# A change to a kernel

A Trainium2 kernel in raw Bass. Each change is traced through the code before it is run; then its result is given, and at the end why.

## The inputs

From the reference program:

~~~python
D_MODEL = 1024
BATCH = 1
SEQ = 512
DEPTH = 2
DEC_BATCH = 8
DEC_SEQ = 4
PAST_LEN = 4096
PAGE_SIZE = 128
POOL_WIDTH = 256
POOL_WINDOWS = (2, 4, 8, 16)
POOL_GROUPS = 4
POOL_GROUP_DIM = POOL_WIDTH // POOL_GROUPS
POOL_HIST = max(POOL_WINDOWS) - 1
CONV_WIDTH = 256
CONV_K = 31
CONV_HIST = CONV_K - 1
N_HEADS = 8
QK_NOPE = 64
QK_ROPE = 32
V_HEAD = 64
Q_LORA = 192
KV_LORA = 128
ROPE_BASE = 10000.0
Q_BLOCK = 128
SCONV_WIDTH = 256
SCONV_K = 3
SCONV_HIST = SCONV_K - 1
N_BRANCH = 4
IN_COLS = POOL_WIDTH + 2 * CONV_WIDTH + Q_LORA + KV_LORA + QK_ROPE + 3 * SCONV_WIDTH + N_BRANCH * D_MODEL
N_GROUPS = 4
EXPERTS_PER_GROUP = 4
N_EXPERTS = N_GROUPS * EXPERTS_PER_GROUP
TOP_K = 2
D_FF_EXPERT = 256
ALPHA = (2 * DEPTH) ** 0.25
BETA = (8 * DEPTH) ** -0.25
LN_EPS = 1e-5
RMS_EPS = 1e-6
kernel_name = 'hybrid_pool_conv_mla_shortconv_hmoe_step'
~~~

The reference program's inputs, by name, type and shape:

~~~text
x_prompt: float32 [1, 512, 1024]
x_sample: float32 [8, 4, 1024]
cache_ckv: float32 [2, 320, 128, 128]
cache_krope: float32 [2, 320, 128, 32]
state_pool: float32 [2, 8, 15, 256]
state_conv: float32 [2, 8, 30, 256]
state_sconv: float32 [2, 8, 2, 256]
page_table: int32 [8, 32]
ln1_g: float32 [2, 1024]
ln1_b: float32 [2, 1024]
ln2_g: float32 [2, 1024]
ln2_b: float32 [2, 1024]
w_in: float32 [2, 1024, 5984]
pool_w: float32 [2, 4, 64, 64]
pool_scale: float32 [2, 256]
conv_w: float32 [2, 31, 256]
conv_b: float32 [2, 256]
conv_ln_g: float32 [2, 256]
conv_ln_b: float32 [2, 256]
q_norm_g: float32 [2, 192]
kv_norm_g: float32 [2, 128]
w_uq: float32 [2, 192, 768]
w_uk: float32 [2, 128, 8, 64]
w_uv: float32 [2, 128, 8, 64]
sconv_w: float32 [2, 3, 256]
p_pool: float32 [2, 256, 1024]
p_conv: float32 [2, 256, 1024]
p_attn: float32 [2, 512, 1024]
p_sconv: float32 [2, 256, 1024]
w_o: float32 [2, 1024, 1024]
router_g: float32 [2, 1024, 4]
router_g_b: float32 [2, 4]
router_e: float32 [2, 1024, 16]
router_e_b: float32 [2, 16]
exp_w_gate: float32 [2, 16, 1024, 256]
exp_w_up: float32 [2, 16, 1024, 256]
exp_w_down: float32 [2, 16, 256, 1024]
~~~

## The kernel

This version passes the check below. Parts that the changes do not touch are left out, as marked.

~~~python
from contextlib import ExitStack
import concourse.bass as bass
from concourse import mybir
ALU = mybir.AluOpType
ACT = mybir.ActivationFunctionType
AX = mybir.AxisListType
F32 = mybir.dt.float32
I32 = mybir.dt.int32
P = 128
D = 1024
KD = D // P
SEQ = 512
DB = 8
DS = 4
HP = SEQ // 2
HS = DB * DS // 2
HN = HP + HS
N = 2 * HN
DEPTH = 2
PAGE = 128
NPAGE = 32
POOLW, POOLH = 256, 15
CONVW, CONVK, CONVH = 256, 31, 30
NH, NOPE, ROPE, VH = 8, 64, 32, 64
QL, KVL = 192, 128
SCW, SCK, SCH = 256, 3, 2
NB = 4
# ... lines 28 to 30 left out
SCALE = (NOPE + ROPE) ** -0.5
# ... lines 32 to 37 left out
SLOTS = 7
TAPS = CONVK + SCK
SLOT = 2048
LOADS = NPAGE // 8
PAIRS = LOADS // 2
# ... lines 43 to 48 left out
def columns4(t, block):
    return t[:, :, block // 2, (block % 2) * P:(block % 2 + 1) * P]
def due(k, sem, n):
    return sem, k.base.get(sem.num, 0) + n
class Chain:
    def __init__(self, k, engine, sem):
        self.k, self.engine, self.sem, self.n = k, engine, sem, 0
    def step(self, ins):
        ins.then_inc(self.sem, 1)
        self.n += 1
    def settle(self, behind=0):
        if self.n > behind:
            self.engine.wait_ge(*due(self.k, self.sem, self.n - behind))
# ... lines 62 to 66 left out
def fill(k, sp, pos, tiles, width, src):
    before = [p for p in range(pos) if p not in POS_SKIP]
    last = [n for n, p in enumerate(before) if p % SLOTS == pos % SLOTS]
    if last:
        sp.wait_ge(*due(k, k.w_free, last[-1] + 1))
    sp.dma_start(slot(k, pos, tiles, width), src).then_inc(k.w_in[pos % SLOTS], 16)
# ... lines 73 to 94 left out
def load_start(k):
    nc = k.nc
    @nc_block(nc)
    def _(block):
# ... lines 99 to 107 left out
        def _(act):
            act.dma_start(k.ident[:], k.d["c_ident"]).then_inc(k.z_out, 16)
            first_rows(k, act, 0)
            for dst, src in ((k.rot, k.d["c_rot"]), (k.sel, k.d["c_sel"]), (k.cos, k.d["c_cos"]), (k.sin, k.d["c_sin"]),
                             (k.pcnt, k.d["c_pcnt"]), (k.cmask, k.d["c_cmask"]), (k.nmask, k.d["c_nmask"]),
                             (k.row, k.d["c_row"])):
                act.dma_start(dst[:], src).then_inc(k.s_const, 16)
            pt = k.d["page_table"].rearrange("b n -> (b n)")[None, :]
            act.dma_start(k.pages[:], pt.broadcast_to([P, DB * NPAGE])).then_inc(k.s_const, 16)
# ... lines 117 to 161 left out
        def _(dve):
# ... lines 163 to 167 left out
            for h in range(2):
                dve.wait_ge(*due(k, k.s_xt, 9 + h))
                nc.vector.tensor_copy(k.xT[:, :, h, HP:HN],
                                      k.ps[:, h, 0:KD * HS].rearrange("p (f n) -> p f n", f=KD)).then_inc(k.s_xc, 1)
# ... lines 172 to 182 left out
def first_index(k, dve):
    nc = k.nc
    v = nc.vector
    ch = Chain(k, dve, k.s_idx)
    dve.wait_ge(*due(k, k.s_const, 16 * 10))
    quads = k.idxf.rearrange("p (n e) -> p n e", e=4)
    for q in range(8):
        pages = k.pages[:].rearrange("p (n q e) -> p n q e", q=8, e=4)[:, :, q, :]
# ... lines 191 to 198 left out
    diff, late, at = k.idxt[:, 0:24].rearrange("p (n e) -> p n e", e=3), k.idxt[:, 24:27], k.idxt[:, 27:32]
    page = quads[:, :, 0]
    for e in range(3):
        ch.step(v.tensor_scalar(late[:, e:e + 1], k.row[:, 0:1], 4.0 * (e + 1), None, ALU.is_ge))
    ch.step(v.tensor_tensor(diff, quads[:, :, 1:4], quads[:, :, 0:3], ALU.subtract))
    ch.settle()
    for e in range(3):
        ch.step(v.scalar_tensor_tensor(page, diff[:, :, e], late[:, e:e + 1], page, ALU.mult, ALU.add))
        ch.settle()
    ch.step(v.tensor_tensor(at[:, 0:1], late[:, 0:1], late[:, 1:2], ALU.add))
    ch.settle()
    ch.step(v.tensor_tensor(at[:, 1:2], at[:, 0:1], late[:, 2:3], ALU.add))
# ... lines 211 to 222 stand in the diff
    src = rows(k.d["w_in"], l, KD)
    if pos == POS_QK:
        both = slot(k, pos, KD, w + ROPE)
        sp.dma_start(both[:, :, 0:w], src[:, :, c:c + w]).then_inc(k.w_in[pos], 16)
        sp.dma_start(both[:, :, w:w + ROPE], src[:, :, C_KV + KVL:C_KV + KVL + ROPE]).then_inc(k.w_in[pos], 16)
    else:
        fill(k, sp, pos, KD, w, src[:, :, c:c + w])
# ... lines 230 to 234 left out
    for name, at, n in ROWS:
        queue.dma_start(k.prow[at:at + n, :], d[name][one].rearrange("a (c p) -> (a c) p", p=P)).then_inc(k.s_prm, 16)
    for at, lo, n, out in ((40, 0, P, 0), (41, P, QL - P, 0), (41, 0, 2 * P - QL, QL - P)):
# ... lines 238 to 249 left out
def project(k, l, n2):
    nc, d, ps = k.nc, k.d, k.ps
    @nc_block(nc)
    def _(block):
        @block.sync
        def _(sp):
# ... lines 256 to 261 left out
            for t, r in ((0, P), (1, QL - P)):
                src = d["w_uq"][one, t * P:t * P + r, :].rearrange("a p (h n) -> p (a h) n", h=NH)
                sp.dma_start(k.wuqn[0:r, t].rearrange("p (h n) -> p h n", h=NH), src[:, :, 0:NOPE]).then_inc(k.s_prm2, 16)
                sp.dma_start(k.wuqr[0:r, t].rearrange("p (h n) -> p h n", h=NH), src[:, :, NOPE:NOPE + ROPE]).then_inc(k.s_prm2, 16)
# ... lines 266 to 284 left out
        def _(act):
# ... lines 286 to 293 left out
            for u, (name, c, pos) in enumerate(A_UNITS):
# ... lines 295 to 297 left out
                src = ps[0:m, 2 * (n % 4):2 * (n % 4) + 2, 0:HN]
# ... lines 299 to 304 left out
                elif name == "qa":
# ... lines 306 to 310 left out
                    last = nc.scalar.activation(k.qa[0:r, c], src[0:r], ACT.Identity, scale=k.prm[0:r, 40 + c:41 + c])
                    if c == 1:
                        last = nc.scalar.copy(k.qa[r:m, c], src[r:m])
# ... lines 314 to 317 left out
                else:
                    dst = {"a": k.ga, "bg": k.dd, "cg": k.cg, "hh": k.hh}[name]
# ... lines 320 to 344 left out
        def _(pe):
# ... lines 346 to 385 left out
            for s in range(2):
                for h in range(2):
                    for c in range(2):
                        t = nc.tensor.transpose(ps[0:HS, 4 + s, h * 256 + c * P:h * 256 + (c + 1) * P], k.kcat[:, s, c, h, :], k.ident[:])
            t.then_inc(k.a_mm, 1)
            pe.wait_ge(*due(k, k.a_evac, 16))
            for h in range(2):
                for c in range(2):
                    t = nc.tensor.transpose(ps[0:HS, 6, h * 256 + c * P:h * 256 + (c + 1) * P], k.kcat[:, 2, c, h, :], k.ident[:])
            t.then_inc(k.a_mm, 1)
        @block.vector
        def _(dve):
# ... lines 398 to 404 stand in the diff
                first_index(k, dve)
            dve.wait_ge(*due(k, k.a_evac, 3))
            dve.wait_ge(*due(k, k.a_zero, 3))
            for c in range(2):
                for src, sums, view, t in ((k.up_p[:, c], k.wp, prompt, POOLH + SEQ), (k.up_s[:, c], k.ws, sample, POOLH + DS)):
                    last, step, i = src, 1, 0
                    for _ in range((2, 4)[c]):
                        lo = 64 if (c, i) in ((0, 1), (1, 3)) else 0
                        out = sums[i % 2]
                        ch.settle()
                        o, a, b = (x[lo:P, ..., s:e] for x, s, e in ((out, 2 * step - 1, t), (last, 2 * step - 1, t), (last, step - 1, t - step)))
                        ch.step(v.tensor_tensor(o, a, b, ALU.add))
                        keep = {(0, 0): 0, (0, 1): 64, (1, 2): 0, (1, 3): 64}.get((c, i))
                        if keep is not None:
                            ch.settle()
                            r = slice(keep, keep + 64)
                            dst = view(k.pooled[r, c])
# ... lines 422 to 430 left out
                        last, step, i = out, 2 * step, i + 1
# ... lines 432 to 453 left out
            ch.settle()
            v.tensor_copy(k.stat[:, 0:1], k.prm[:, 32:33]).then_inc(k.a_done, 1)
            for tap in range(SCK):
                for c in range(2):
                    for src, dst in zip(windows(k.v_p, k.v_s, c, tap), (prompt(k.cv[:, c]), sample(k.cv[:, c]))):
                        if tap == 0:
                            ch.step(v.tensor_scalar(dst, src, k.sw[:, c, 0:1], None, ALU.mult))
                        else:
                            ch.settle(3)
                            ch.step(v.scalar_tensor_tensor(dst, src, k.sw[:, c, tap:tap + 1], dst, ALU.mult, ALU.add))
# ... lines 464 to 478 stand in the diff
B_UNITS = (["krr:D", "kro:D", "qss:A", "kss:A", "cmean:D", "wuk:A", "qn0:A", "qn1:A", "cvar:A", "qn2:A", "qn3:A", "qr0:D", "qr1:D",
            "rot0:D", "rot1:D", "ql:D", "mix0:A", "mix1:A", "qrep:A"] + [f"kn{i}:A" for i in range(4)]
# ... lines 481 to 484 left out
    return sum(name.endswith(engine) for name in B_UNITS[:upto])
# ... lines 486 to 491 stand in the diff
    KEYS = 8 * 32
    fresh = ps[:, S, KEYS:2 * KEYS]
    def quadrant(b):
        return slice(32 * b, 32 * b + 32)
    def bank(name):
        return ps[:, 2 * (B_AT[name] % 4):2 * (B_AT[name] % 4) + 2, :]
    def both(name, m=P):
# ... lines 499 to 502 left out
    def _(block):
        @block.sync
        def _(sp):
# ... lines 506 to 509 left out
            for b in range(DB):
# ... lines 511 to 516 left out
            for dst, full, part, w in ((d["new_ckv_prompt"], k.ckvn, None, KVL), (d["new_krope_prompt"], k.krn, None, ROPE)):
                for i in range(4):
                    sp.dma_start(dst[one, 0, i * P:(i + 1) * P].rearrange("a t c -> (a t) c"), full[:, i, :]).then_inc(k.s_out, 16)
            for dst, part in ((d["new_ckv_sample"], k.ckvs), (d["new_krope_sample"], k.krs)):
# ... lines 521 to 557 stand in the diff
            def take(name):
                act.wait_ge(*due(k, k.b_mm, B_AT[name] + 1))
            def taken(ins):
                ins.then_inc(k.b_A, 1)
            def queries(i):
                take(f"qn{i}")
                for e in range(2):
                    t = s.copy(k.q96[0:NOPE, 2 * i + e], both(f"qn{i}")[NOPE * e:NOPE * e + NOPE])
                taken(t)
            take("qss")
            s.activation(k.rq[:, 0:4], bank("qss")[:, 0, 0:4], ACT.Sqrt, scale=1.0 / QL, bias=k.eps[:, 1:2])
# ... lines 569 to 585 left out
            for c in range(2):
                s.activation(k.bb[:, c], k.yc[:, c], ACT.Silu, scale=k.prm[:, 36 + c:37 + c], bias=k.prm[:, 38 + c:39 + c]).then_inc(k.b_sq, 1)
# ... lines 588 to 602 left out
            for i in range(TURNS + 2):
                j = i - 2
                if j >= 0:
                    if j >= 1:
                        act.wait_ge(*due(k, k.c_v, j))
                    for e in range(2):
                        act.wait_ge(*due(k, k.c_t, 2 * j + e + 1))
                        s.copy(k.probT[:, e, 0:width(j)], ps[:, T + e, 0:width(j)]).then_inc(k.c_pt, 1)
                if i < TURNS:
                    act.wait_ge(*due(k, k.c_m, i + 1))
                    if i >= 3:
                        act.wait_ge(*due(k, k.c_t, 2 * (i - 2)))
# ... lines 615 to 623 stand in the diff
                act.wait_ge(*due(k, k.d_m, u + 3))
                if u >= 1:
                    act.wait_ge(*due(k, k.d_pt, 2 * u))
                s.activation(k.prob2.rearrange("p (j i n) -> p i j n", j=8, n=32), ps[:, 0:4, 0:KEYS].rearrange("p i (j n) -> p i j n", n=32),
                             ACT.Exp, bias=k.nmx[:, h, i + 1:i + 2], scale=SCALE, accum_out=k.sums[:, h, i + 1:i + 2]).then_inc(k.d_exp, 1)
                s.activation(k.fade[:, h, i:i + 1], k.mxs[:, h, i:i + 1], ACT.Exp, bias=k.nmx[:, h, i + 1:i + 2], scale=SCALE).then_inc(k.d_fade, 1)
                for g in range(2):
                    act.wait_ge(*due(k, k.d_pt, 2 * u + g + 1))
                    if u == 0:
                        act.wait_ge(*due(k, k.c_v, TURNS))
                    else:
                        act.wait_ge(*due(k, k.d_pv, 2 * u + g - 1))
                    s.copy(k.pT[:, g].rearrange("p j n -> p (j n)"), ps[:, T + g, :]).then_inc(k.d_ptc, 1)
        @block.vector
        def _(dve):
# ... lines 639 to 663 left out
            v.tensor_scalar(k.rqp[:], k.rq[:, 0:4], SCALE, None, ALU.mult).then_inc(k.b_qn, 1)
            v.tensor_scalar(k.nrq[:], k.rq[:, 0:4], -SCALE, None, ALU.mult).then_inc(k.b_qn, 1)
# ... lines 666 to 706 left out
            i = v.tensor_tensor(k.qrep[:, 4].rearrange("p b (n t) -> p b n t", n=NH), bank("qdr")[:, 0, 0:256].rearrange("p (n b t) -> p b n t", n=NH, t=DS),
                                k.rq[:, 4:36].rearrange("p (b t) -> p b t", t=DS)[:, :, None, :].broadcast_to([P, DB, NH, DS]), ALU.mult)
            taken(i)
            def divide(i):
                dve.wait_ge(*due(k, k.c_exp, 2 * i + 2))
                ch.step(v.reciprocal(k.rs[:, i, :], k.sm[:, i, :]))
                ch.settle()
# ... lines 714 to 716 left out
            def block_keep(qb):
                dve.wait_ge(*due(k, k.c_v, 4 * qb + 4))
# ... lines 719 to 735 stand in the diff
                dve.wait_ge(*due(k, k.d_pv, 2 * u + 2))
                dve.wait_ge(*due(k, k.d_o, u + 1))
                v.scalar_tensor_tensor(k.outs[:, h, :], k.outs[:, h, :], k.fade[:, h, i:i + 1], ps[:, V, 0:P], ALU.mult, ALU.add).then_inc(k.d_o, 1)
                if i == LOADS - 1:
                    ch2.settle()
                    ch2.step(v.reciprocal(k.sums[:, h, 0:1], k.sums[:, h, 0:1]))
                    ch2.settle()
                    dve.wait_ge(*due(k, k.d_o, u + 2))
                    v.tensor_scalar(k.outs[:, h, :], k.outs[:, h, :], k.sums[:, h, 0:1], None, ALU.mult).then_inc(k.d_fin, 1)
            def finish(h):
                dve.wait_ge(*due(k, k.d_ft, h + 1))
                v.tensor_copy(k.lat[:, :, h, :].rearrange("p n (b t) -> p b n t", t=DS),
                              ps[:, MISC, 0:P].rearrange("p (b n t) -> p b n t", b=4, n=NH)).then_inc(k.d_lat, 1)
            for i in range(TURNS):
                w = width(i)
                dve.wait_ge(*due(k, k.c_s, i + 1))
                s = ps[:, S + 2 * (i % 2):S + 2 * (i % 2) + 2, :]
                ch.step(v.tensor_tensor(s[:, :, w - P:w], s[:, :, w - P:w], k.cmask[:, None, :].broadcast_to([P, 2, P]), ALU.add))
                ch.settle()
                ch.step(v.tensor_reduce(k.mx[:, i, :], s[:, :, 0:w], AX.X, ALU.max))
                ch.settle()
                v.tensor_scalar(k.nm[:, i, :], k.mx[:, i, :], k.nrq[:, i // 4:i // 4 + 1], None, ALU.mult).then_inc(k.c_m, 1)
                if i >= 1:
# ... lines 759 to 789 stand in the diff
                dve.wait_ge(*due(k, k.d_s, u + 1))
                ch2.step(v.tensor_reduce(k.top[:, u:u + 1], ps[:, 0:4, 0:KEYS], AX.XY, ALU.max))
                ch2.settle()
                ch2.step(v.tensor_tensor(k.mxs[:, h, i + 1:i + 2], k.mxs[:, h, i:i + 1], k.top[:, u:u + 1], ALU.max))
# ... lines 794 to 812 stand in the diff
                    finish(0)
            gather_values(STEPS - 1)
            finish(1)
        @block.tensor
        def _(pe):
# ... lines 818 to 904 left out
            def scores(i):
                qb, pair = i // 4, i % 4
                if i >= 2:
                    pe.wait_ge(*due(k, k.c_exp, 2 * (i - 1)))
# ... lines 909 to 912 left out
            def values(j):
                qb, pair = j // 4, j % 4
                pe.wait_ge(*due(k, k.c_pt, 2 * j + 2))
                if qb >= 2 and pair == 0:
                    pe.wait_ge(*due(k, k.c_cc, qb - 1))
                for b in range(qb + 1):
                    for e in range(2):
                        n = 2 * pair + e
                        t = m.matmul(ps[VH * e:VH * e + VH, O + qb % 2, pair * P:(pair + 1) * P], k.vh[:, b, n * VH:(n + 1) * VH],
                                     k.probT[:, e, b * P:(b + 1) * P], start=(b == 0), stop=(b == qb), skip_group_check=True)
                t.then_inc(k.c_v, 1)
            def turn(j):
                for e in range(2):
                    pe.wait_ge(*due(k, k.c_on, 2 * j + e + 1))
                    if j >= 1:
                        pe.wait_ge(*due(k, k.c_pt, 2 * j - 1 + e))
                    for b in range(j // 4 + 1):
# ... lines 930 to 936 stand in the diff
                        out = fresh[quadrant(b), h * HS:(h + 1) * HS]
                        m.matmul(out, k.qs[:, 4 * h + b, :], k.ckvT[:, h, HP:HN], start=True, stop=False, skip_group_check=True)
                        t = m.matmul(out, k.qrep[0:32, BLOCKS, 4 * h + b, :], k.krnew[0:32, h, :], start=False, stop=True, skip_group_check=True)
                t.then_inc(k.d_sn, 1)
            def cache_scores(s):
                h = s // LOADS
                pe.wait_ge(*due(k, k.d_kr, 4 * s + 4))
                pe.wait_ge(*due(k, k.d_kc, 4 * s + 4))
# ... lines 945 to 951 stand in the diff
                        for b in range(4):
# ... lines 953 to 959 stand in the diff
            def turn_probs(s, g):
                pe.wait_ge(*due(k, k.d_exp, s + 1))
# ... lines 962 to 966 left out
            def cache_values(s, g):
                pe.wait_ge(*due(k, k.d_ptc, 2 * s + g + 1))
# ... lines 969 to 990 stand in the diff
            for h in range(2):
                t = m.transpose(ps[0:HS, MISC, 2 * P + h * P:2 * P + (h + 1) * P], k.pn[:, h, :], k.ident[:])
            t.then_inc(k.d_pnt, 1)
            pe.wait_ge(*due(k, k.d_pnc, 1))
            for h in range(2):
                for b in range(4):
                    t = m.matmul(ps[quadrant(b), V, h * P:(h + 1) * P], k.pnT[0:HS, h, quadrant(b)], k.ckvs[0:HS, h, :], start=True, stop=True, skip_group_check=True)
            t.then_inc(k.d_pvn, 1)
            for s in range(STEPS):
                if s + 1 < STEPS:
# ... lines 1001 to 1009 left out
def fill_branch(k, l, sp, mp, b):
    d, tiles = k.d, BRANCH_TILES[b]
    pos = POS_BRANCH + 2 * (NB * mp + b)
    p = (d["p_pool"], d["p_conv"], d["p_attn"], d["p_sconv"])[b]
    fill(k, sp, pos, tiles, 256, rows(p, l, tiles)[:, :, 256 * mp:256 * mp + 256])
    c = C_GATE + b * D + 256 * mp
    fill(k, sp, pos + 1, KD, 256, rows(d["w_in"], l, KD)[:, :, c:c + 256])
def merge(k, l):
    nc, d, ps = k.nc, k.d, k.ps
# ... lines 1019 to 1025 left out
    def place(n):
        return POS_BRANCH + 2 * n
    def blocks(n):
        w = slot(k, place(n) + 1, KD, 256)
        return w[:, 0:H, 0:P], w[:, H:KD, 0:P], w[:, 0:H, P:2 * P], w[:, H:KD, P:2 * P]
    def sums(n):
        used = BRANCH_TILES[units[n][1]] * 256
        free = [k.ring[:, place(n) % SLOTS, used + i * H * P:used + (i + 1) * H * P] for i in range((SLOT - used) // (H * P))]
# ... lines 1034 to 1036 left out
    def _(block):
        @block.sync
# ... lines 1039 to 1045 stand in the diff
        @block.tensor
        def _(pe):
# ... lines 1048 to 1052 left out
            def project_branch(n, mi):
                b = units[n][1]
                w = slot(k, place(n), BRANCH_TILES[b], 256)
# ... lines 1056 to 1114 left out
        def _(act):
            s = nc.scalar
            act.wait_ge(*due(k, k.e_cm, 1))
            s.copy(k.cc[:, :, :, HP:HN], ps[:, 7, 0:P].rearrange("p (i h n) -> p i h n", i=4, h=2)).then_inc(k.e_c, 1)
            for n in range(len(units)):
# ... lines 1120 to 1123 left out
                s.copy(p1, A).then_inc(k.e_k, 1)
# ... lines 1125 to 1127 left out
                s.copy(u2, A).then_inc(k.e_k, 1)
# ... lines 1129 to 1131 left out
                s.copy(u3, A).then_inc(k.e_k, 1)
# ... lines 1133 to 1203 left out
def place(g):
# ... lines 1205 to 1221 left out
def norm_root(act, nc, k, s, i, r):
    act.wait_ge(*due(k, s.mv, i + 1))
    nc.scalar.activation(k.rn[0:r, i, 0:1], k.mv[0:r, i, 1:2], ACT.Sqrt, bias=k.eps[0:r, 0:1]).then_inc(s.sd, 1)
def norm_apply(act, nc, k, s, i, r, out=None):
    x = k.x1[0:r, i, :]
    act.wait_ge(*due(k, s.rs, i + 1))
    nc.scalar.activation(x if out is None else out, x, ACT.Identity, scale=k.rn[0:r, i, 0:1], bias=k.rn[0:r, i, 1:2]).then_inc(s.z, 1)
def experts(k, l, n1, n2):
    nc, d, ps = k.nc, k.d, k.ps
# ... lines 1231 to 1233 left out
    last = l == DEPTH - 1
# ... lines 1235 to 1239 left out
        at = set_of(g) * WSET
# ... lines 1241 to 1248 left out
    def _(block):
        @block.sync
        def _(sp):
            one = bass.ds(l, 1)
            sp.wait_ge(*due(k, k.s_out, 16 * (3 + 3 * DB + 8 + 4)))
# ... lines 1254 to 1257 left out
            if l:
                for n, name in enumerate(("ln2_g", "ln2_b")):
                    sp.dma_start(k.lnq[:, n, :], d[name][bass.ds(l - 1, 1)].broadcast_to([P, D])).then_inc(k.m_ln2, 16)
# ... lines 1261 to 1284 left out
            for _, e, part in FETCHES:
                if part == 0:
                    sp.wait_ge(*due(k, k.m_gu, place(earlier(e)) + 1))
                    gate_up(e)
                else:
                    sp.wait_ge(*due(k, k.m_dn, place(earlier(e)) + 1))
                    down(e)
            if last:
                sp.wait_ge(*due(k, k.m_dn, max(place(g) for g in USES if set_of(g) == WSETS) + 1))
                for n, name in enumerate(("ln2_g", "ln2_b")):
                    sp.dma_start(k.lnp[:, n, :], d[name][one].broadcast_to([P, D])).then_inc(k.m_ln2, 16)
            sp.wait_ge(*due(k, k.m_dn, max(place(g) for g in USES if set_of(g) == WSETS + 1) + 1))
# ... lines 1297 to 1309 left out
            else:
                for i, (c, r) in enumerate(TOKENS):
# ... lines 1312 to 1315 left out
                    for lo, hi, dst in Y_OF[i]:
                        sp.dma_start(dst(d), k.x1[lo:hi, i, :]).then_inc(k.z_out, 16)
                sp.wait_ge(*due(k, k.z_out, 16 * (1 + sum(len(x) for x in Y_OF))))
        @block.gpsimd
        def _(pool):
# ... lines 1321 to 1331 left out
            def gather(t):
                at = bass.IndirectOffsetOnAxis(ap=k.ids[:, ORDER[t], 0:1], axis=0)
                pool.indirect_dma_start(k.xg[:, t % 2, :], None, k.x1_rows, at, bounds_check=N - 1, oob_is_err=False).then_inc(k.g_in[t % 2], 16)
            def scatter(t):
                at = bass.IndirectOffsetOnAxis(ap=k.ids[:, ORDER[t], 1:2], axis=0)
                pool.indirect_dma_start(k.y_rows, at, k.out[:, t % 2, :], None, bounds_check=2 * N - 1, oob_is_err=False).then_inc(k.y_out[t % 2], 16)
            def chosen(u, w):
                gu, dn = weights(NE + u)
                at = bass.IndirectOffsetOnAxis(ap=k.wids[:, u:u + 1], axis=0)
                dst, table = ((gu[:, 0], k.gate_table), (gu[:, 1], k.up_table), (dn, k.down_table))[w]
# ... lines 1342 to 1512 left out
        def _(act):
# ... lines 1514 to 1539 left out
            s.activation(k.ge[:], k.ge[:], ACT.Exp).then_inc(k.m_ra, 1)
            act.wait_ge(*due(k, k.m_r, 2))
            s.activation(k.e2[:], k.e2[:], ACT.Exp).then_inc(k.m_ra, 1)
            def keep_rows(t):
# ... lines 1544 to 1546 left out
                s.copy(k.xgT[:, t % 2].rearrange("p (b f) n -> p b (f n)", b=2), ps[:, 4:6, :]).then_inc(k.m_xtc, 1)
            def keep_out(t):
# ... lines 1549 to 1551 left out
                s.copy(k.out[:, t % 2, 0:512], ps[:, 0, :]).then_inc(k.m_yA, 1)
# ... lines 1553 to 1563 left out
            def turned(i, half=KD):
                c, r = TOKENS[i]
                act.wait_ge(*due(k, n2.t, i + 1))
                for f in range(half):
                    t = s.activation(flat[:, f, c:c + r], ps[:, 4 + 2 * (i % 2) + f // 4, (f % 4) * P:(f % 4) * P + r], ACT.Identity,
                                     scale=k.prm[:, f:f + 1], bias=k.prm[:, KD + f:KD + f + 1])
# ... lines 1570 to 1581 left out
        def _(dve):
            v = nc.vector
            ch = Chain(k, dve, k.m_chain)
            def step(ins):
                ch.step(ins)
                ch.settle()
# ... lines 1588 to 1590 left out
            v.tensor_reduce(k.brow[:], k.rb.rearrange("p f c -> p c f"), AX.X, ALU.add).then_inc(k.m_gr, 1)
# ... lines 1592 to 1690 left out
            v.tensor_scalar(k.ids.rearrange("p t c -> p c t"), back[:, 0:2, :], float(LOST), None, ALU.add).then_inc(k.m_ids, 1)
# ... lines 1692 to 1736 left out
            if not last:
                turned(3, KD // 2)
                turned(4, KD // 2)
            if last:
                x = k.x1[0:TOKENS[4][1], 4, :]
                dve.wait_ge(*due(k, k.m_ln2, 16 * 4))
                dve.wait_ge(*due(k, n2.z, 5))
                step(v.tensor_tensor(x, x, k.lnp[0:TOKENS[4][1], 0, :], ALU.mult))
# ... lines 1745 to 1751 stand in the diff
    pool.dma_reset(range(first, first + len(k.pool_sems)))
    pool.sem_clear(range(first, first + len(k.pool_sems)))
# ... lines 1754 to 1759 left out
def build(nc, dram):
# ... lines 1761 to 1763 left out
    with ExitStack() as ctx:
        ctx.enter_context(nc.allow_non_contiguous_dma(reason="small parameters, features onto partitions"))
        def sb(name, shape, dt=F32):
            return ctx.enter_context(nc.sbuf_tensor(name, shape, dt))
        k.ps = ctx.enter_context(nc.psum_tensor("ps", [P, 8, 512], F32))
        k.xT = sb("xT", [P, KD, 2, HN])
        STREAM = 15 * 8 * P
        ARENA = 22528
        space = sb("space", [P, STREAM + ARENA])
        stream, arena = space[:, 0:STREAM], space[:, STREAM:STREAM + ARENA]
        k.ring = stream[:, 0:SLOTS * SLOT].rearrange("p (s n) -> p s n", s=SLOTS)
        k.ident, k.ones, k.rot = sb("ident", [P, P]), sb("ones", [P, P]), sb("rot", [P, P])
# ... lines 1776 to 1783 stand in the diff
        k.prm, taps = k.par[:, 0:43], k.par[:, 43:43 + 2 * TAPS].rearrange("p (c t) -> p c t", c=2)
        k.cw, k.sw = taps[:, :, 0:CONVK], taps[:, :, CONVK:TAPS]
        k.fifth = sb("fifth", [P, 4352])
# ... lines 1787 to 1790 left out
        k.stail = k.fifth[0:HS, 2816:4352].rearrange("p (s h n) -> p s h n", s=3, h=2)
        k.wuv, k.poolw = sb("wuv", [P, NH * VH]), sb("poolw", [P, 2, P])
        k.router, k.rbias = sb("router", [P, KD, NG + NE]), sb("rbias", [P, NG + NE])
        k.stat = sb("stat", [P, 2])
        at = 0
# ... lines 1796 to 1808 left out
        at = 0
# ... lines 1810 to 1814 left out
        at = shared
        k.lat = take(NH, 2, HS)
        at = shared + 4 * 2 * HN
        k.cc = take(4, 2, HN)
        queries = at
        at = shared + 4 * 2 * HN
# ... lines 1821 to 1826 left out
        at = work + 3 * 2 * 512 + 2 * 512 + 4 * 32
        k.rqp, k.nrq, k.rq = take(4), take(4), take(36)
        at = queries + 4 * 2 * HN
        k.sqc, k.rk, k.rc = take(2, 2, HN), take(2, HN), take(2, HN)
        at = work - 2 * 2 * HN - DB * 32 - 2 * P - 2 * HS
        k.sqq = take(2, 2, HN)
        at = shared
# ... lines 1834 to 1842 left out
        at = early
        k.hpool, k.hconv, k.hsc, k.prow, k.crow = take(256), take(2, 256), take(256), take(P), take(256)
        at = work
        k.prob, k.probT = take(3, 2, 512), take(2, 512)
        k.mx, k.nm, k.sm, k.rs = (take(16, 2) for _ in range(4))
        at = work
        kr1, k.prob2, last, k.pT = take(4, 256), take(1024), take(1024), take(2, 4, P)
        at = work + 3 * 2 * 512 + 2 * 512 + 4 * 32 + 4 + 4 + 36
        k.mxs, k.nmx, k.sums, k.fade, k.top = take(2, 5), take(2, 5), take(2, 5), take(2, 4), take(STEPS)
        at = queries
        k.kT, more = take(TURNED, 1024), take(2, 1024)
        assert at <= work - DB * 32 - 2 * P - 2 * HS
# ... lines 1855 to 1861 stand in the diff
        at = queries + 4 * 2 * HN
        k.merged, k.sg = take(KD, 2, HN), take(2, 2, 2, HN)
        k.part, k.spare, late = take(3, HN), take(4 * P), take(2, KD // 2, HN)
        at = queries
# ... lines 1866 to 1869 left out
        at = WSETS * WSET - STREAM
        k.lnp = take(2, D)
        assert at <= queries + 4 * 2 * HN
        at = queries + 4 * 2 * HN
        k.h, k.hT, k.sgf, k.out = take(2, FF), take(2, 2, P), take(2, FF), take(2, D)
        assert at <= queries + 4 * 2 * HN + KD * 2 * HN
        at = queries + 4 * 2 * HN
        k.cmp, k.here, k.into, k.sent = take(MORE, NE), take(2, 5, P), take(10, TILES), take(2, 5, 3, TILES)
        at = queries + 4 * 2 * HN + KD * 2 * HN
        k.x1 = take(5, D)
        at = queries + 4 * 2 * HN + 2 * FF + 2 * 2 * P + 2 * FF + 2 * D
# ... lines 1881 to 1885 left out
        k.both, k.addr, k.far, k.none = take(5, NE), take(5, NE), take(5, NE), take(MORE)
# ... lines 1887 to 1895 left out
        k.valid, k.before = sb("valid", [P, 5]), sb("before", [P, P])
        k.first_e, k.iota_u, k.more_e, k.wrow = sb("first_e", [P, NE]), sb("iota_u", [P, MORE]), sb("more_e", [P, NE]), sb("wrow", [P, 1])
        k.iota_p, k.iota_t, k.bits = sb("iota_p", [P, P]), sb("iota_t", [P, TILES]), sb("bits", [P, 3], I32)
        k.sloti, k.tile_i = sb("sloti", [P, 2, 5], I32), sb("tile_i", [P, 2, 5], I32)
        k.over = sb("over", [P, NE], I32)
        k.wids, k.ids = sb("wids", [P, MORE], I32), sb("ids", [P, TILES, 2], I32)
        k.meta = sb("meta", [P, 2, 5, 3])
        k.x_rows = nc.dram_tensor("x_rows", [N, D], F32, kind="Internal").ap()
        k.x1_rows = nc.dram_tensor("x1_rows", [N, D], F32, kind="Internal").ap()
        k.y_rows = nc.dram_tensor("y_rows", [2 * N, D], F32, kind="Internal").ap()
        k.gate_table = d["exp_w_gate"].rearrange("l e (p k) n -> (l e p) (k n)", k=KD)
# ... lines 1907 to 1913 stand in the diff
        k.base, k.per_layer = {}, []
        def layer(name, count):
            k.per_layer.append((sem(name), count))
            return k.per_layer[-1][0]
        k.s_const, k.s_set, k.s_xt, k.s_xc, k.s_idx, k.s_rows, k.z_out = sem("s_const"), sem("s_set"), sem("s_xt"), sem("s_xc"), sem("s_idx"), sem("s_rows"), sem("z_out")
# ... lines 1919 to 1925 left out
        k.c_s, k.c_t, k.c_v, k.c_m, k.c_exp = sem("c_s"), sem("c_t"), sem("c_v"), sem("c_m"), sem("c_exp")
        k.c_on, k.c_pt, k.c_ct, k.c_cc = sem("c_on"), sem("c_pt"), sem("c_ct"), sem("c_cc")
        k.d_sn, k.d_kr, k.d_kc, k.d_s, k.d_m, k.d_exp = layer("d_sn", 1), layer("d_kr", 32), layer("d_kc", 32), layer("d_s", 8), layer("d_m", 10), layer("d_exp", 8)
        k.d_fade, k.d_pt, k.d_ptc, k.d_pv, k.d_o = layer("d_fade", 8), layer("d_pt", 16), layer("d_ptc", 16), layer("d_pv", 16), layer("d_o", 9)
        k.d_pn, k.d_pnt, k.d_pnc, k.d_pvn, k.d_fin = layer("d_pn", 2), layer("d_pnt", 1), layer("d_pnc", 1), layer("d_pvn", 1), layer("d_fin", 2)
        k.d_ft, k.d_lat, k.d_chain = layer("d_ft", 2), layer("d_lat", 2), layer("d_chain", 31)
# ... lines 1932 to 1949 left out
        k.c_in = [sem(f"c_in{i}") for i in range(KEEP)]
        k.c_inr = [sem(f"c_inr{i}") for i in range(4)]
        k.pool_sems = k.c_in + k.c_inr + [sem(f"more{i}") for i in range(5)]
        assert [s.num for s in k.pool_sems] == list(range(k.c_in[0].num, k.c_in[0].num + len(k.pool_sems)))
        k.g_in, k.y_out = k.pool_sems[0:2], k.pool_sems[2:4]
        k.o_in = [k.pool_sems[4 + 2 * i:6 + 2 * i] for i in range(WSETS + 2)]
        k.prompt_sems = [k.c_s, k.c_t, k.c_v, k.c_m, k.c_exp, k.c_on, k.c_pt, k.c_ct, k.c_cc]
# ... lines 1957 to 1986 left out
def constants():
# ... lines 1988 to 2013 left out
    row = np.zeros((P, 13), f)
# ... lines 2015 to 2035 left out
~~~

## The check

Each version is built for the chip and then run in the instruction-level simulator with its race detector on. The run must end, and the outputs must be finite and agree with the reference within bounds. A version can fail by a data race, a semaphore race, a deadlock, NaN or inf, wrong values, a read of memory that it has not written, or a refusal by the build. The simulator fills memory that was never written with NaN and refuses most reads of bytes that still belong to an earlier tile.

## Change 1, to the kernel above

~~~diff
--- before.py
+++ after.py
@@ -211,12 +211,16 @@
     ch.settle()
     ch.step(v.scalar_tensor_tensor(at[:, 2:3], at[:, 1:2], -4.0, k.row[:, 0:1], ALU.mult, ALU.add))
     ch.settle()
-    ch.step(v.tensor_scalar(at[:, 3:4], at[:, 2:3], 2.0, None, ALU.mult))
-    ch.step(v.tensor_scalar(at[:, 4:5], at[:, 2:3], 2.0, 1.0, ALU.mult, ALU.add))
+    for i in range(4):
+        ch.step(v.tensor_scalar(k.idxt[:, i:i + 1], at[:, 2:3], 4.0, float(i), ALU.mult, ALU.add))
+    for i in range(2):
+        ch.step(v.tensor_scalar(k.idxt[:, 4 + i:5 + i], at[:, 2:3], 2.0, float(i), ALU.mult, ALU.add))
     ch.settle()
     ch.step(v.tensor_scalar(k.idxr[:], page, 4.0, at[:, 2:3], ALU.mult, ALU.add))
-    for e in range(2):
-        ch.step(v.tensor_scalar(k.idx.rearrange("p (n e) -> p n e", e=2)[:, :, e], page, 8.0, at[:, 3 + e:4 + e], ALU.mult, ALU.add))
+    for i in range(4):
+        ch.step(v.tensor_scalar(k.idx.rearrange("p (n e) -> p n e", e=4)[:, :, i], page[:, 0:4], 16.0, k.idxt[:, i:i + 1], ALU.mult, ALU.add))
+    for i in range(2):
+        ch.step(v.tensor_scalar(k.idx2.rearrange("p (n e) -> p n e", e=2)[:, :, i], page[:, 4:8], 8.0, k.idxt[:, 4 + i:5 + i], ALU.mult, ALU.add))
     ch.step(v.tensor_scalar(k.before[:], k.cmask[:], 0.5 * NEG, None, ALU.is_lt))
 def projection(k, sp, l, pos):
     w, c = A_WIDTH[pos], A_COLUMN[pos]
@@ -398,7 +402,8 @@
             ch = Chain(k, dve, k.a_chain)
             v = nc.vector
             if l:
-                v.tensor_scalar(k.idx[:], k.idx[:], float(k.n_pool * PAGE // 16), None, ALU.add).then_inc(k.s_idx, 1)
+                v.tensor_scalar(k.idx[:], k.idx[:], float(k.n_pool * PAGE // 8), None, ALU.add).then_inc(k.s_idx, 1)
+                v.tensor_scalar(k.idx2[:], k.idx2[:], float(k.n_pool * PAGE // 16), None, ALU.add).then_inc(k.s_idx, 1)
                 v.tensor_scalar(k.idxr[:], k.idxr[:], float(k.n_pool * PAGE // 32), None, ALU.add).then_inc(k.s_idx, 1)
                 v.tensor_scalar(k.wrow[:], k.wrow[:], float(NE * P), None, ALU.add).then_inc(k.s_idx, 1)
             else:
@@ -464,15 +469,19 @@
             ch.settle()
             v.tensor_tensor(k.dd[:], k.dd[:], k.cv[:], ALU.mult).then_inc(k.a_done, 1)
 STEPS = 8
-WIDE = 2 * STEPS
 KEEP = 8
-AHEAD = 6
 TURNED = 6
-def load_keys(k, pool, u):
-    p, b = u // 4, u % 4
-    row = (4 * (p // PAIRS) + b) * PAIRS + p % PAIRS
-    at = bass.IndirectOffsetOnAxis(ap=k.idx[:, row:row + 1], axis=0)
-    pool.indirect_dma_start(k.ckv[u % KEEP], None, k.ckv_table, at).then_inc(k.c_in[u % KEEP], 16)
+def cached(k, s, b):
+    place, at = (2 * s + b // 2, b % 2) if s < LOADS else (4 * ((s - LOADS) // 2) + b, s % 2)
+    return place, k.ckv[place][:, 1024 * at:1024 * at + 1024]
+def load_keys(k, pool, s, b):
+    place, dst = cached(k, s, b)
+    at = bass.IndirectOffsetOnAxis(ap=k.idx[:, LOADS * b + s:LOADS * b + s + 1], axis=0)
+    pool.indirect_dma_start(dst, None, k.ckv_table, at).then_inc(k.c_in[place], 16)
+def load_wide(k, pool, u):
+    row = PAIRS * (u % 4) + u // 4
+    at = bass.IndirectOffsetOnAxis(ap=k.idx2[:, row:row + 1], axis=0)
+    pool.indirect_dma_start(k.ckv[u], None, k.ckv_table2, at).then_inc(k.c_in[u], 16)
 def load_rotary(k, pool, h, b):
     at = bass.IndirectOffsetOnAxis(ap=k.idxr[:, 4 * h + b:4 * h + b + 1], axis=0)
     pool.indirect_dma_start(k.ckr[b], None, k.kr_table, at).then_inc(k.c_inr[b], 16)
@@ -486,6 +495,7 @@
 def attend(k, l):
     nc, d, ps = k.nc, k.d, k.ps
     TURNS = 4 * 4
+    FRESH = 6
     S, T, O = 0, 4, 6
     V, MISC = 6, 7
     BLOCKS = KVL // 32
@@ -521,37 +531,46 @@
                 for h in range(2):
                     sp.dma_start(dst[one, 4 * h:4 * h + 4].rearrange("a b t c -> (a b t) c"), part[0:HS, h, :]).then_inc(k.s_out, 16)
             sp.wait_ge(*due(k, k.d_pv, 2 * (STEPS - 3) + 2))
-            fill_branch(k, l, sp, 0, 0)
+            sp.wait_ge(*due(k, k.d_kr, 4 * STEPS))
+            for b in range(2):
+                fill_branch(k, l, sp, 0, b)
         @block.gpsimd
         def _(pool):
             for b in range(4):
                 if b < 3:
                     load_rotary(k, pool, 0, b)
-                load_keys(k, pool, b)
+                load_keys(k, pool, 0, b)
             pool.wait_ge(*due(k, k.b_kr, 1))
             pool.wait_ge(*due(k, k.b_ckv, 1))
             pool.wait_ge(*due(k, k.b_z, 1))
             for b in range(4):
-                pool.wait_ge(*due(k, k.c_in[b], 16))
+                pool.wait_ge(*due(k, k.c_in[b // 2], 32))
             for g in range(2):
                 keys = prompt(k.krp[NOPE:HEADK])[:, None].broadcast_to([ROPE, 4, 2, HP])
                 nc.gpsimd.tensor_copy(k.k96[NOPE:HEADK, 4 * g:4 * g + 4].rearrange("p n (h t) -> p n h t", h=2), keys).then_inc(k.b_kk, 1)
             pool.wait_ge(*due(k, k.b_kk, 2))
             pool.wait_ge(*due(k, k.b_mm, B_AT["kn3"] + 1))
-            for u in range(4, AHEAD):
-                load_keys(k, pool, u)
-                pool.wait_ge(*due(k, k.c_in[u], 16))
+            for s in range(1, LOADS - 1):
+                for b in range(4):
+                    load_keys(k, pool, s, b)
+                    pool.wait_ge(*due(k, k.c_in[2 * s + b // 2], 16 * (b % 2 + 1)))
             pool.wait_ge(*due(k, k.s_out, 16 * (3 + 3 * DB + 8 + 4)))
             load_rotary(k, pool, 0, 3)
-            load_keys(k, pool, KEEP - 2)
+            for b in range(2):
+                load_keys(k, pool, LOADS - 1, b)
             pool.wait_ge(*due(k, k.c_v, TURNS))
-            load_keys(k, pool, KEEP - 1)
-            pool.wait_ge(*due(k, k.d_kr, 4 * LOADS))
-            for b in range(4):
-                load_rotary(k, pool, 1, b)
-            for u in range(KEEP, WIDE):
-                pool.wait_ge(*due(k, k.d_pv, 4 * (u // 4 - 1)))
-                load_keys(k, pool, u)
+            for b in range(2, 4):
+                load_keys(k, pool, LOADS - 1, b)
+            for s in range(LOADS):
+                if s == 0:
+                    pool.wait_ge(*due(k, k.d_kr, 4 * LOADS))
+                    pool.wait_ge(*due(k, k.d_s, 2))
+                    for b in range(4):
+                        load_rotary(k, pool, 1, b)
+                pool.wait_ge(*due(k, k.d_pv, 2 * s + 2))
+                pool.wait_ge(*due(k, k.d_s, s + 3))
+                for e in range(2):
+                    load_wide(k, pool, 2 * s + e)
         @block.scalar
         def _(act):
             s = nc.scalar
@@ -615,9 +634,12 @@
                     for e in range(2):
                         s.activation(k.prob[:, i % 3, e, 0:width(i)], ps[:, S + 2 * (i % 2) + e, 0:width(i)], ACT.Exp, bias=k.nm[:, i, e:e + 1],
                                      scale=k.rqp[:, i // 4:i // 4 + 1], accum_out=k.sm[:, i, e:e + 1]).then_inc(k.c_exp, 1)
-            act.wait_ge(*due(k, k.d_m, 2))
-            for h in range(2):
-                s.activation(k.pn[:, h, :], k.sn[:, h, :], ACT.Exp, bias=k.nmx[:, h, 0:1], scale=SCALE, accum_out=k.sums[:, h, 0:1]).then_inc(k.d_pn, 1)
+                if i == FRESH + 2:
+                    act.wait_ge(*due(k, k.d_m, 2))
+                    for h in range(2):
+                        s.activation(k.pn[:, h, :], k.sn[:, h, :], ACT.Exp, bias=k.nmx[:, h, 0:1], scale=SCALE, accum_out=k.sums[:, h, 0:1]).then_inc(k.d_pn, 1)
+            act.wait_ge(*due(k, k.c_v, TURNS))
+            s.copy(columns4(k.cc, 3), ps[:, O + 1, :].rearrange("p (i n) -> p i n", i=4)).then_inc(k.c_cc, 1)
             act.wait_ge(*due(k, k.c_t, 2 * TURNS))
             for u in range(STEPS):
                 h, i = u // LOADS, u % LOADS
@@ -719,17 +741,16 @@
                 v.tensor_copy(columns4(k.cc, qb), ps[:, O + qb % 2, :].rearrange("p (i n) -> p i n", i=4)).then_inc(k.c_cc, 1)
             ch2 = Chain(k, dve, k.d_chain)
             def turn_rotary(s, b):
-                if s >= 2:
-                    dve.wait_ge(*due(k, k.d_s, s - 1))
+                if s >= 3:
+                    dve.wait_ge(*due(k, k.d_s, s - 2))
                 dve.wait_ge(*due(k, k.c_inr[b], 16 * (s // LOADS + 1)))
-                v.transpose(k.krT[s % 2][:, b, :], k.ckr[b][:, KEYS * (s % LOADS):KEYS * (s % LOADS) + KEYS]).then_inc(k.d_kr, 1)
+                v.transpose(k.krT[s % 3][:, b, :], k.ckr[b][:, KEYS * (s % LOADS):KEYS * (s % LOADS) + KEYS]).then_inc(k.d_kr, 1)
             def turn_keys(u):
                 if u >= TURNED:
                     dve.wait_ge(*due(k, k.d_s, (u - TURNED) // 4 + 1))
-                s, b = u // 4, u % 4
-                wide = 4 * (s // 2) + b
-                dve.wait_ge(*due(k, k.c_in[wide % KEEP], 16 * (wide // KEEP + 1)))
-                v.transpose(k.kT[:, u % TURNED, :], k.ckv[wide % KEEP][:, 1024 * (s % 2):1024 * (s % 2) + 1024]).then_inc(k.d_kc, 1)
+                place, src = cached(k, u // 4, u % 4)
+                dve.wait_ge(*due(k, k.c_in[place], 32 if u < 4 * LOADS else 48))
+                v.transpose(k.kT[:, u % TURNED, :], src).then_inc(k.d_kc, 1)
             def gather_values(u):
                 h, i = u // LOADS, u % LOADS
                 dve.wait_ge(*due(k, k.d_fade, u + 1))
@@ -759,31 +780,27 @@
                     divide(i - 1)
                 if i % 4 == 3 and i >= 7:
                     block_keep(i // 4 - 1)
+                if i == FRESH:
+                    dve.wait_ge(*due(k, k.d_sn, 1))
+                    ch2.step(v.tensor_copy(k.maskT[:], fresh[:, 32:32 + HS]))
+                    ch2.settle()
+                    for h in range(2):
+                        ch2.step(v.tensor_tensor(k.sn[:, h, :], fresh[:, h * HS:(h + 1) * HS], k.maskT[:], ALU.add))
+                    ch2.settle()
+                    for h in range(2):
+                        ch2.step(v.reduce_max(k.mxs[:, h, 0:1], k.sn[:, h, :], AX.X))
+                    ch2.settle()
+                    for h in range(2):
+                        v.tensor_scalar(k.nmx[:, h, 0:1], k.mxs[:, h, 0:1], -SCALE, None, ALU.mult).then_inc(k.d_m, 1)
                 if 8 <= i < 12:
                     turn_rotary(0, i - 8)
             divide(TURNS - 1)
-            turn_keys(0)
-            turn_keys(1)
-            dve.wait_ge(*due(k, k.d_sn, 1))
-            ch2.step(v.tensor_copy(k.maskT[:], fresh[:, 32:32 + HS]))
-            ch2.settle()
-            for h in range(2):
-                ch2.step(v.tensor_tensor(k.sn[:, h, :], fresh[:, h * HS:(h + 1) * HS], k.maskT[:], ALU.add))
-            ch2.settle()
-            for h in range(2):
-                ch2.step(v.reduce_max(k.mxs[:, h, 0:1], k.sn[:, h, :], AX.X))
-            ch2.settle()
-            for h in range(2):
-                v.tensor_scalar(k.nmx[:, h, 0:1], k.mxs[:, h, 0:1], -SCALE, None, ALU.mult).then_inc(k.d_m, 1)
-            turn_keys(2)
-            turn_keys(3)
-            block_keep(3)
+            for b in range(4):
+                turn_keys(b)
             dve.wait_ge(*due(k, k.c_t, 2 * TURNS))
             for b in range(4):
                 turn_rotary(1, b)
             turn_keys(4)
-            dve.wait_ge(*due(k, k.d_pnt, 1))
-            v.tensor_copy(k.pnT[0:HS].rearrange("p h n -> p (h n)"), ps[0:HS, MISC, 2 * P:4 * P]).then_inc(k.d_pnc, 1)
             turn_keys(5)
             for u in range(STEPS):
                 h, i = u // LOADS, u % LOADS
@@ -794,19 +811,23 @@
                 ch2.settle()
                 v.tensor_scalar(k.nmx[:, h, i + 1:i + 2], k.mxs[:, h, i + 1:i + 2], -SCALE, None, ALU.mult).then_inc(k.d_m, 1)
                 if u == 0:
-                    dve.wait_ge(*due(k, k.d_pvn, 1))
-                    v.tensor_copy(k.outs[:].rearrange("p h n -> p (h n)"), ps[:, V, 0:2 * P]).then_inc(k.d_o, 1)
+                    dve.wait_ge(*due(k, k.d_pnt, 1))
+                    v.tensor_copy(k.pnT[0:HS].rearrange("p h n -> p (h n)"), ps[0:HS, MISC, 2 * P:4 * P]).then_inc(k.d_pnc, 1)
                 if u + 1 < STEPS:
                     turn_keys(4 * u + 6)
                     turn_keys(4 * u + 7)
+                if u == 0:
+                    dve.wait_ge(*due(k, k.d_pvn, 1))
+                    v.tensor_copy(k.outs[:].rearrange("p h n -> p (h n)"), ps[:, V, 0:2 * P]).then_inc(k.d_o, 1)
                 if u >= 1:
                     gather_values(u - 1)
                 dve.wait_ge(*due(k, k.d_fade, u + 1))
                 ch2.settle()
                 ch2.step(v.scalar_tensor_tensor(k.sums[:, h, 0:1], k.sums[:, h, 0:1], k.fade[:, h, i:i + 1], k.sums[:, h, i + 1:i + 2], ALU.mult, ALU.add))
+                for s in range(2 if u == 0 else u + 3, min(u + 4, STEPS)):
+                    for b in range(4):
+                        turn_rotary(s, b)
                 if u + 2 < STEPS:
-                    for b in range(4):
-                        turn_rotary(u + 2, b)
                     turn_keys(4 * u + 8)
                     turn_keys(4 * u + 9)
                 if u == LOADS + 1:
@@ -930,7 +951,7 @@
                         t = m.transpose(ps[:, T + e, b * P:(b + 1) * P], k.prob[:, j % 3, e, b * P:(b + 1) * P], k.ident[:])
                     t.then_inc(k.c_t, 1)
             def new_scores():
-                pe.wait_ge(*due(k, k.c_exp, 2 * TURNS - 2))
+                pe.wait_ge(*due(k, k.c_exp, 2 * FRESH - 2))
                 m.transpose(fresh[:, 32:32 + HS], k.nmask[0:HS, 0:4].rearrange("p b q -> p (b q)"), k.ident[0:HS, 0:HS])
                 for h in range(2):
                     for b in range(4):
@@ -945,7 +966,6 @@
                 if s >= 1:
                     pe.wait_ge(*due(k, k.d_exp, s))
                 else:
-                    pe.wait_ge(*due(k, k.d_m, 2))
                     pe.wait_ge(*due(k, k.c_exp, 2 * TURNS))
                 for c in range(BLOCKS + 1):
                     for i in range(4):
@@ -953,7 +973,7 @@
                             if c < BLOCKS:
                                 keys = k.kT[quadrant(i), (4 * s + b) % TURNED, :].rearrange("p (j c n) -> p c j n", j=8, n=32)[:, c]
                             else:
-                                keys = k.krT[s % 2][quadrant(i), b, :]
+                                keys = k.krT[s % 3][quadrant(i), b, :]
                             t = m.matmul(ps[quadrant(b), i, 0:KEYS], k.qrep[quadrant(i), c, 4 * h + b, :], keys,
                                          start=(c == 0), stop=(c == BLOCKS), skip_group_check=True)
                 t.then_inc(k.d_s, 1)
@@ -969,22 +989,23 @@
                 pe.wait_ge(*due(k, k.d_o, s + 1))
                 for j in range(4):
                     for b in range(4):
-                        at = 1024 * (s % 2) + (4 * g + j) * P
-                        t = m.matmul(ps[quadrant(b), V, 0:P], k.pT[:, g, j, quadrant(b)], k.ckv[(4 * (s // 2) + b) % KEEP][:, at:at + P],
+                        t = m.matmul(ps[quadrant(b), V, 0:P], k.pT[:, g, j, quadrant(b)], cached(k, s, b)[1][:, (4 * g + j) * P:(4 * g + j + 1) * P],
                                      start=(g == 0 and j == 0), stop=(g == 1 and j == 3), skip_group_check=True)
                 t.then_inc(k.d_pv, 1)
             def finish(h):
                 pe.wait_ge(*due(k, k.d_fin, h + 1))
                 m.transpose(ps[:, MISC, 0:P], k.outs[:, h, :], k.ident[:]).then_inc(k.d_ft, 1)
             for i in range(TURNS + 3):
+                if i == FRESH:
+                    new_scores()
+                if i == FRESH + 2:
+                    pe.wait_ge(*due(k, k.d_m, 2))
                 if i < TURNS:
                     scores(i)
                 if 0 <= i - 3:
                     values(i - 3)
                 if 0 <= i - 2 < TURNS:
                     turn(i - 2)
-                if i == TURNS:
-                    new_scores()
             cache_scores(0)
             pe.wait_ge(*due(k, k.d_pn, 2))
             pe.wait_ge(*due(k, k.c_cc, 4))
@@ -1039,7 +1060,7 @@
         def _(sp):
             for x in k.prompt_sems:
                 sp.sem_clear(x)
-            for n in range(1, 4 * NB):
+            for n in range(2, 4 * NB):
                 fill_branch(k, l, sp, n // NB, n % NB)
             for i in range(4):
                 fill(k, sp, POS_WO + i, 2, D, rows(d["w_o"], l, KD)[:, 2 * i:2 * i + 2, :])
@@ -1745,7 +1766,7 @@
                 v.tensor_tensor(x, x, k.lnp[0:TOKENS[4][1], 1, :], ALU.add).then_inc(k.m_y, 1)
 def forget_caches(k, pool):
     for i in range(KEEP):
-        pool.wait_ge(*due(k, k.c_in[i], 32))
+        pool.wait_ge(*due(k, k.c_in[i], 48))
     for i in range(4):
         pool.wait_ge(*due(k, k.c_inr[i], 32))
     first = k.pool_sems[0].num
@@ -1776,8 +1797,8 @@
         k.rotrep, k.sel = sb("rotrep", [P, P]), sb("sel", [P, 4 * P])
         k.cos, k.sin, k.pcnt = sb("cos", [P, N]), sb("sin", [P, N]), sb("pcnt", [P, 2, 2, HN])
         k.cmask, k.nmask = sb("cmask", [P, P]), sb("nmask", [HS, DB, 32])
-        k.row, k.pages, k.idx = sb("row", [P, 1 + 4 + 8]), sb("pages", [P, DB * NPAGE], I32), sb("idx", [P, DB * PAIRS], I32)
-        k.idxr = sb("idxr", [P, DB], I32)
+        k.row, k.pages, k.idx = sb("row", [P, 1 + 4 + 8]), sb("pages", [P, DB * NPAGE], I32), sb("idx", [P, 4 * LOADS], I32)
+        k.idx2, k.idxr = sb("idx2", [P, 4 * PAIRS], I32), sb("idxr", [P, DB], I32)
         k.idxf, k.idxt, k.pick = sb("idxf", [P, DB * LOADS]), sb("idxt", [P, DB * LOADS]), k.row[:, 5:13]
         k.rank = k.row[:, 1:5]
         k.eps, k.par = sb("eps", [P, 2]), sb("par", [P, 44 + 2 * TAPS])
@@ -1855,7 +1876,7 @@
         at = shared + NH * 2 * HS
         kr0, k.outs, k.pnT, k.maskT, k.sn, k.pn = take(4, 256), take(2, P), take(2, P), take(HS), take(2, HS), take(2, HS)
         assert at <= shared + 4 * 2 * HN
-        k.krT = [kr0, kr1]
+        k.krT = [kr0, kr1, last.rearrange("p (b n) -> p b n", b=4)]
         places = [stream[:, i * 16 * P:(i + 1) * 16 * P] for i in (4, 5, 0, 1, 2, 3)]
         k.ckv = places + [k.fifth[:, 2304:4352], more.rearrange("p c n -> p (c n)")]
         k.ckr = [stream[:, (12 + i) * 8 * P:(13 + i) * 8 * P] for i in range(3)] + [k.fifth[:, 1280:2304]]
@@ -1907,7 +1928,8 @@
         k.up_table = d["exp_w_up"].rearrange("l e (p k) n -> (l e p) (k n)", k=KD)
         k.down_table = d["exp_w_down"].rearrange("l e (p j) n -> (l e p) (j n)", j=2)
         k.n_pool = d["cache_ckv"].shape[1]
-        k.ckv_table = d["cache_ckv"].rearrange("l n (r j) c -> (l n r) (j c)", j=16)
+        k.ckv_table = d["cache_ckv"].rearrange("l n (r j) c -> (l n r) (j c)", j=8)
+        k.ckv_table2 = d["cache_ckv"].rearrange("l n (r j) c -> (l n r) (j c)", j=16)
         k.kr_table = d["cache_krope"].rearrange("l n (r j) c -> (l n r) (j c)", j=32)
         def sem(name):
             return ctx.enter_context(nc.semaphore(name))
~~~

### Trace

1. Inventory, in the diff's order.
   - `first_index`: `idxt[:, 0:6]` written; `idx` at 8-row granularity, new `idx2` at 16-row.
   - Layer-1 offsets: `idx`, `idx2`; one more `s_idx` increment.
   - Loaders: `cached`, narrow `load_keys` (1024 floats), `load_wide` (2048 floats), `c_in`.
   - `attend`: `FRESH = 6`; sync queue fills two branches, with a `d_kr` wait.
   - gpsimd: new load order. ACT: `pn` at i = 8, block 3 copied by ACT (bank 7, `c_cc`).
   - DVE: three `krT` buffers, `fresh` (bank 0) read at i = 6, `pnT` and `outs` moved.
   - PE: `new_scores` at i = 6, `d_m` wait before `scores(8)`.
   - merge starts at branch 2; `forget_caches` waits 48; allocations and tables.

2. Indices. `at[:, 2:3]` is the sub-row 0..3 of a page, as `idxr = page * 4 + at2` with 32-row table rows shows. An 8-row table has 16 rows per page, so `page * 16 + 4 * at2 + i` is right; `page * 8 + 2 * at2 + i` suits 16 rows. `quads` is [P, 8, 4], so `page[:, 0:4]` is h = 0 and `page[:, 4:8]` is h = 1. Column `LOADS * b + s` matches (n e) with e = 4, and `PAIRS * (u % 4) + u // 4` matches e = 2. `idxt[:, 0:6]` overlays `diff`, whose last reader is followed by `ch.settle()`; column 29 (`at2`) is untouched. Layer offsets `n_pool*16` and `n_pool*8` equal the table rows per layer. All `s_idx` waits in view come from the chain's own count; others are left out.

3. Does data sit where it is read? Steps 0..3 use places 2s + b//2, half b%2: s = 0 in 0 and 1, s = 3 in 6 and 7. Steps 4 and 5 use wide places 0..3, steps 6 and 7 places 4..7, half s%2. Rows 16e + 8(s%2) equal 8·(s−4) for the second half, agreeing with `krT` slices `KEYS * (s % LOADS)`.

4. Counts of `c_in[place]`: two narrow loads give 32, one wide gives 48. `turn_keys` waits 32 or 48; gpsimd waits 16 then 32 with one load outstanding; `forget_caches` waits 48. Two loads in flight together on one semaphore are only waited on for the full total, which the Trainium skill's 16-engine count requires.

5. Reuse. `load_wide` into places 2s, 2s+1 waits `d_pv` 2s+2 (PE values of step s) and `d_s` s+3, past step s's transposes. s = 0: `d_pv` 2, `d_s` 3; s = 3: `d_pv` 8, `d_s` 6, needing scores of step 5 only, whose places 0..3 came from s = 0 and 1. No cycle there: step 6's `turn_keys(24)` is in DVE trip u = 4 and needs load s = 2 (`d_pv` 6, `d_s` 5), both already reached by then.

6. Rotary. Trip u = 0 turns s = 2 and 3, u = 1 turns 4, u = 4 turns 7, u = 5 none; total `d_kr` 32. s = 3 reuses `krT[0]` after `d_s` 1, s = 4 `krT[1]` after `d_s` 2. `load_rotary(1)` waits `d_kr` 16, reached at u = 0, and `d_s` 2, which DVE has passed before it asks for `c_inr` 32. `krT[2]` is `last`, work+2048..3072, the bytes of `prob[:, 2]`; DVE has waited `c_t` 32, the end of PE's reads of `prob`. The name `last` had no other printed user.

7. Fills. At `d_pv` 12, steps 0..5 are finished, freeing places 0..3 = stream chunks 4, 5, 0, 1. `d_kr` 32 frees `ckr[0:2]`, chunk 6. Four consecutive slots 4, 5, 6, 0 would fit. `POS_BRANCH` is left out; the added wait fits slot 6. merge correspondingly begins at 2.

8. `c_cc`: DVE gives three at i = 7, 11, 15; ACT gives one after `c_v` 16. Could ACT's increment meet the wait for 2 in `values(12)`? No: `c_v` 16 follows it. The last wait is for all 4. ACT reads bank 7 and `block_keep(2)` bank 6; PE writes `MISC` only after `c_cc` 4.

9. `new_scores` at i = 6 waits `c_exp` 10, so turns 0..4 have left banks 0 and 1. It writes bank 0 columns 256..303. `scores(6)` has qb = 1, two key blocks, columns 0..255; its starts clear bits, not data. `scores(8)`, three blocks, would overwrite `fresh`, and PE first waits `d_m` 2, raised after `sn` was read. Its operands were made before the turns by engines whose later `c_m`/`c_exp` counts PE has met, as far as printed.

10. Neighbours of the moved DVE reads. At i = 6 DVE raises `c_m` 7, runs `divide(5)` (`c_exp` 12), then copies `fresh` and adds from bank 0. ACT, released by `c_m` 7, runs the exponential of turn 6, reading `ps[:, S + 0, 0:256]`, also bank 0. Nothing printed orders these two: `divide(5)` covers turn 5 only. The columns are disjoint and both sides only read. The Trainium skill's PSUM page says simultaneous ScalarE and VectorE reads of one bank and quadrant do collide on silicon, so this is a real exposure there. Formerly `new_scores` came after turn 14, with the exponentials still reading only banks 2 and 3. As a memory race it has no write; whether the check counts two reads as a bank conflict is the open point.

11. Removed waits. `cache_scores(0)` lost `d_m` 2, now taken at i = 8. `pnT` waits `d_pnt` after `d_s` 1; PE issues `cache_scores(0)`, then the `pn` transposes, then waits `d_pnc`. DVE gives `pnc`, turns keys 6 and 7, then waits `d_pvn`: no cycle. ACT's `pn` at i = 8 waits `d_m` 2, given at DVE i = 6. `d_m` (10), `d_pn` (2) and `d_o` (9) totals are unchanged.

12. Earlier `sn`, `maskT`, `pn` in `shared`: distinct from `kr0` and `lat`. Other tenants of those bytes are left out. `mxs`, `nmx`, `sums` lie past `rq`, clear of `prob` and `rs`. Space grows by 32 bytes per partition; the total cannot be formed.

13. Weighing. Counts, places, indices and waits hold. The riskiest access is the bank 0 read at i = 6: against PE it is closed by `pe.wait_ge(*due(k, k.d_m, 2))`, against ACT it is read beside read on disjoint columns. The forecast is a pass, with a bank conflict the main alternative.

Verdict before the run: it passes the check (chance of passing: 62 in 100).

### Result

The version failed with a data race.

~~~text
PsumBankConflict: PSUM bank conflict (core 0): Activation READ(ps) and the earlier DVE READ(ps) both use PSUM bank 0, partitions 0-31, and nothing orders them: the earlier instruction is DVE instruction #304 and engine Activation is only synchronized with DVE instructions through #300.
Prior Instruction I-1639 : DVE TensorCopy wait:S[d_sn]>=1 out=[dt.float32@space_set+21920:[[37888, 128], [1, 16]]] in=[dt.float32@ps_set+288:[[4096, 128], [1, 16]]]  update:S[d_chain]++1
Current Instruction I-1323 : ACT Activation wait:S[c_t]>=8 out=[dt.float32@space_set+33344:[[37888, 128], [1, 256]], dt.float32@space_set+37516:[[37888, 128], [1, 1]]] in=[dt.float32@ps_set:[[4096, 128], [1, 256]], dt.float32@space_set+37484:[[37888, 128], [1, 1]], dt.float32@space_set+37569:[[37888, 128], [1, 1]], 0] func=ActivationFunctionType.Exp  update:S[c_exp]++1
~~~

## Trying a fix

Step 10 found it: DVE's I-1639 is the `maskT` copy of `fresh`, Activation's I-1323 the `Exp` of turn 6. Repair: run the block one turn later, where `divide(6)` has waited `c_exp` 14 and PE's `d_m` wait still holds back `scores(8)`.

~~~diff
--- before.py
+++ after.py
@@ -781,5 +781,5 @@
                 if i % 4 == 3 and i >= 7:
                     block_keep(i // 4 - 1)
-                if i == FRESH:
+                if i == FRESH + 1:
                     dve.wait_ge(*due(k, k.d_sn, 1))
                     ch2.step(v.tensor_copy(k.maskT[:], fresh[:, 32:32 + HS]))
~~~

At i = 7 both exponentials of turn 6 are behind DVE, turn 7 uses banks 2 and 3, and turn 8 cannot enter bank 0 before `d_m` 2. DVE reaches the block through `c_s` 8 and `c_v` 4, which PE gives before that wait, so no cycle appears. No count changes. A hidden fault remains possible: `turn_keys(4)` and `turn_keys(5)` no longer follow `c_v` 16, and the earlier owner of those `kT` bytes is left out. A pass is likelier. Chance of passing: 76 in 100.

The patched version passed the check.

The run confirms that the reads of `fresh` at i = 7 pass the detector and that no other fault shows; the patched version was not run on a chip. It cures the fault: DVE has met `c_exp` 14 first. The early `new_scores` stays; the reads come one turn later, still before `d_m` 2 lets PE into `scores(8)`.

## Why change 1 failed

The Trainium skill's PSUM page decides the case: two engines may not be in one bank and quadrant at once, reads against reads and disjoint columns included. Before the change, `d_sn` 1 followed `c_exp` 30, which left only turn 15 in banks 2 and 3, and `divide(TURNS - 1)` had waited `c_exp` 32. After the change, DVE raises `c_m` 7, which ACT's exponentials of turn 6 wait for, and then reads bank 0 having waited only for `c_exp` 12. On a chip, overlapping reads raise `PSUM_COLLISION` and mostly return wrong data.

The trace in hindsight. Step 10 found the exact pair and the missing order, then step 13 discounted it. Step 10 wrote "whether the check counts two reads as a bank conflict is the open point", and step 13 left it at "read beside read on disjoint columns". Step 13's "Counts, places, indices and waits hold" is false of the waits: none orders this pair.

The printed check names "a data race" without saying whether a bank conflict between two reads is one; the first result shows that it is.

The deciding counts of steps 6, 8 and 9 recheck: `d_kr` 32, the `c_cc` order, `c_exp` 10 and columns 256 to 303. The patched version keeps them all.

To carry over. When a PSUM access moves into a loop where another engine works in the same bank and quadrant, check that it ends before the semaphore increment which releases that engine's access, or starts after that access has signalled its completion. Disjoint columns and two reads are no excuse.
